# A change to a kernel

A Trainium2 kernel in Tile. Each change is traced through the code before it is run; then its result is given, and at the end why.

## The inputs

From the reference program:

~~~python
D_MODEL = 1024
BATCH = 1
SEQ = 1024
DEPTH = 2
GRID_W = 64
CTX_LEN = 256
HEAD = 64
D_RWKV = D_MODEL // 2
H_RWKV = D_RWKV // HEAD
D_CONV = D_MODEL // 4
D_FOUR = D_MODEL - D_RWKV - D_CONV
FOUR_GROUP = 64
G_FOUR = D_FOUR // FOUR_GROUP
LORA_W = 64
LORA_A = 64
LORA_G = 128
D_RWKV_IN = 3 * D_RWKV + 2 * LORA_W + 2 * LORA_A + LORA_G
RWKV_SPLITS = (D_RWKV, 2 * D_RWKV, 3 * D_RWKV, 3 * D_RWKV + LORA_W, 3 * D_RWKV + 2 * LORA_W,
               3 * D_RWKV + 2 * LORA_W + LORA_A, 3 * D_RWKV + 2 * LORA_W + 2 * LORA_A)
D_IN = D_RWKV_IN + 3 * D_CONV + D_FOUR
CONV_W = 3
N_GROUPS = 4
EXPERTS_PER_GROUP = 8
N_EXPERTS = N_GROUPS * EXPERTS_PER_GROUP
TOP_K = 2
D_EXPERT = D_MODEL // 2
MOE_BLOCK = 128
RMS_EPS = 1e-6
GN_EPS = 64e-5
kernel_name = "hybrid_rwkv7_shortconv_fourier_hmoe_dit"
_drawn_inputs = setup_inputs
def setup_inputs(seed: int = 0) -> dict:
    key = jax.random.key(seed)
    k = jax.random.split(key, 32)
    f32 = jnp.float32
    L, D = DEPTH, D_MODEL
    def nrm(i, shape, s):
        return jax.random.normal(k[i], shape, f32) * s
    return {
        "x": nrm(0, (BATCH, SEQ, D), 1.0),
        "c": nrm(1, (BATCH, D), 1.0),
        "ctx": nrm(2, (BATCH, CTX_LEN, D), 1.0),
        "c_ctx": nrm(3, (D,), 1.0),
        "ada_w": nrm(4, (L, D, 6 * D), 0.5 * D ** -0.5),
        "ada_b": nrm(5, (L, 6 * D), 0.02),
        "norm1_g": 1.0 + nrm(6, (L, D), 0.05),
        "norm2_g": 1.0 + nrm(7, (L, D), 0.05),
        "w_in": nrm(8, (L, D, D_IN), D ** -0.5),
        "mu_shift": jax.random.uniform(k[9], (L, D_RWKV_IN), f32),
        "decay_w0": jax.random.uniform(k[10], (L, 2, D_RWKV), f32, -6.0, -1.0),
        "decay_w2": nrm(11, (L, 2, LORA_W, D_RWKV), 0.5 * LORA_W ** -0.5),
        "iclr_a0": nrm(12, (L, 2, D_RWKV), 0.1),
        "iclr_a2": nrm(13, (L, 2, LORA_A, D_RWKV), 0.5 * LORA_A ** -0.5),
        "gate_g2": nrm(14, (L, LORA_G, D_RWKV), LORA_G ** -0.5),
        "k_k": 0.85 + nrm(15, (L, D_RWKV), 0.05),
        "k_a": 1.0 + nrm(16, (L, D_RWKV), 0.05),
        "r_k": nrm(17, (L, H_RWKV, HEAD), 0.1),
        "gn_w": 1.0 + nrm(18, (L, D_RWKV), 0.05),
        "gn_b": nrm(19, (L, D_RWKV), 0.02),
        "conv_w": nrm(20, (L, CONV_W, D_CONV), 0.5),
        "conv_gain": 1.0 + nrm(21, (L, D_CONV), 0.05),
        "four_gain": 1.0 + nrm(22, (L, D_FOUR), 0.05),
        "w_out": nrm(23, (L, D, D), D ** -0.5),
        "router_g_w": nrm(24, (L, D, N_GROUPS), D ** -0.5),
        "router_g_b": nrm(25, (L, N_GROUPS), 0.01),
        "router_e_w": nrm(26, (L, D, N_EXPERTS), D ** -0.5),
        "router_e_b": nrm(27, (L, N_EXPERTS), 0.01),
        "exp_gate": nrm(28, (L, N_EXPERTS, D, D_EXPERT), D ** -0.5),
        "exp_up": nrm(29, (L, N_EXPERTS, D, D_EXPERT), D ** -0.5),
        "exp_down": nrm(30, (L, N_EXPERTS, D_EXPERT, D), D_EXPERT ** -0.5),
        "final_g": 1.0 + nrm(31, (D,), 0.05),
    }
def setup_inputs(seed=0):
    import zlib
    import numpy as np
    out = dict(_drawn_inputs(seed))
    spreads = {}
    factors = {'decay_w2': 4.782,
     'iclr_a0': 5.141,
     'k_a': 2.698,
     'gn_w': 4.719,
     'gn_b': 7.865,
     'conv_gain': 3.537,
     'four_gain': 3.595,
     'router_g_b': 20.278,
     'router_e_b': 21.201,
     'norm2_g': 2.686}
    for name, (base, spread) in spreads.items():
        noise = np.random.default_rng([zlib.crc32(name.encode()), seed]).standard_normal(out[name].shape)
        drawn = base * np.exp(spread * noise) if base else spread * noise
        out[name] = __import__('jax').numpy.asarray(drawn.astype(out[name].dtype))
    for name, factor in factors.items():
        out[name] = (out[name] * factor).astype(out[name].dtype)
    return out
~~~

## The kernel

This version passes the check below. Parts that the changes do not touch are left out, as marked.

~~~python
import math
import numpy as np
from contextlib import nullcontext
import concourse.bass as bass
import concourse.tile as tile
import concourse.bacc as bacc
from concourse import mybir
F32 = mybir.dt.float32
F32R = mybir.dt.float32r
I32 = mybir.dt.int32
U32 = mybir.dt.uint32
AF = mybir.ActivationFunctionType
OP = mybir.AluOpType
AX = mybir.AxisListType
PSUM = bass.MemoryType.PSUM
DRAM = bass.MemoryType.DRAM
P = 128
D = 1024
L = 1024
LC = 256
T = L + LC
NT = T // P
KD = D // P
DEPTH = 2
# ... lines 25 to 28 left out
C = 64
NCH = T // C
CC = math.exp(-0.5)
EPS = 1e-6
# ... lines 33 to 40 stand in the diff
Q = 32 * C + 32
U_ = 2 * Q
VOFF = {}
_o = 0
for _n, _w in (("g1", 8), ("mu", 15), ("w0", 8), ("a0", 8), ("kk", 4), ("ka", 4), ("rk", 4), ("gnw", 4),
               ("gnb", 4), ("cw", 6), ("cg", 2), ("fg", 2), ("g2", 8), ("ab", 48)):
    VOFF[_n] = (_o, _w)
# ... lines 48 to 63 stand in the diff
        for ins, w in points:
            self.left += w * n / total
            first = True
            while self.cost is not None and self.left > self.cost / 2:
                self.left -= self.cost
                self.one(self.tc.issue_after(ins) if first else nullcontext())
                first = False
    def free(self, n=1e9, until=None):
        while self.cost is not None and n > 0 and not (until and until()):
            n -= self.cost
            self.one(nullcontext())
class K:
    def __init__(self, tc, a):
        self.tc, self.nc, self.a = tc, tc.nc, a
# ... lines 78 to 81 left out
        return self.sp.tile(shape, dt, name="ld", bufs=NL)
    def hl(self, shape, dt):
        return self.sp.tile(shape, dt, name="hl", bufs=NH)
    def wk(self, shape, dt):
        return self.sb.tile(shape, dt, name="wk", bufs=NW)
    def st(self, shape, dt):
        return self.sc.tile(shape, dt, name="st", bufs=NS)
    def xg(self):
        return self.sb.tile([P, D], F32, name="xg", bufs=3)
    def split(self, hi, lo, src, eng=None):
        nc = self.nc
        nc.scalar.activation(hi, src, AF.Copy)
        (eng or nc.vector).tensor_tensor(lo, src, hi.bitcast(F32), op=OP.subtract)
    def consts(self, pool):
        nc, a = self.nc, self.a
        self.ident = pool.tile([P, P], F32, name="ident")
# ... lines 98 to 105 left out
        self.hsel2 = pool.tile([P, 2], F32, name="hsel2")
# ... lines 107 to 126 left out
    def ada(self, cols, wt, bt, ps, dst=None):
        nc, a = self.nc, self.a
        st = {}
# ... lines 130 to 141 left out
        def work(k, ws):
            if k == 0:
                st["ps"] = ps()
            for q, p in enumerate(part):
                nc.tensor.matmul(st["ps"][p, :], self.cc[:, k, :], ws[q // 2][:, q % 2 * 512:q % 2 * 512 + 512],
                                 start=(k == 0), stop=(k == KD - 1))
            if k < KD - 1:
                return
            b = st["b"]
            for q, (p, (l, cs)) in enumerate(zip(part, half)):
                nc.vector.tensor_tensor(b[p, :], st["ps"][p, :], b[p, :], op=OP.add)
                if dst is None:
                    nc.sync.dma_start(self.mod[l][:, cs], b[p, :])
                    continue
                pt = ps()
                for j in range(4):
                    nc.tensor.matmul(pt[:, 2 * j:2 * j + 2], b[p, j * P:(j + 1) * P], self.ident[p, p], start=True,
                                     stop=True)
                nc.vector.tensor_copy(dst[:, 4 * q:4 * q + 4].rearrange("p q s -> p (q s)"), pt[:, :8])
        return [(lambda k=k: loads(k), lambda ws, k=k: work(k, ws)) for k in range(KD)]
    def norm_tile(self, xt, sp, n=D):
        nc = self.nc
        sq = sp.tile([P, n], F32, name="nrm_sq")
        ss = sp.tile([P, 1], F32, name="nrm_ss")
        nc.scalar.activation(sq, xt, AF.Square, accum_out=ss)
        sd = sp.tile([P, 1], F32, name="nrm_sd")
        nc.scalar.activation(sd, ss, AF.Sqrt, bias=self.eps[:, 0:1], scale=1.0 / n)
# ... lines 169 to 171 left out
    def begin(self, l):
        tc, nc = self.tc, self.nc
        self.hp = tc.alloc_tile_pool(name="hp", bufs=1, reuse_waits="tile")
        self.hh = self.hp.tile([P, KD, T], F32R, name="hh")
        self.hl_ = self.hp.tile([P, KD, T], F32R, name="hl")
        self.n1 = tc.alloc_tile_pool(name="n1", bufs=2, reuse_waits="tile")
        self.n1p = tc.alloc_tile_pool(name="n1p", bufs=2, space=PSUM, reuse_waits="tile")
        self.am = self.n1.tile([P, 8, 2], F32, name="am", bufs=1)
        self.vt = self.vts[l]
# ... lines 181 to 185 left out
        hp = self.hp
        wr = hp.tile([P, KD, P], F32, name="wr")
        self.nc.sync.dma_start(wr, self.a["w_in"][l, j])
        wh = hp.tile([P, KD, P], F32R, name="wh", bufs=2)
# ... lines 190 to 197 left out
    def norm1(self, t0, xs):
        nc = self.nc
        n, w = len(xs), 1 if t0 < 2 else 0
        for k in range(KD):
# ... lines 202 to 204 left out
            hf = self.n1.tile([P, 512], F32, name="hf", bufs=3)
            if k % 2:
                nc.scalar.activation(hf[:, :n * P], ps[:, :n * P], AF.Identity, bias=self.mc[:, k, w:w + 1],
                                     scale=self.am[:, k, w:w + 1])
# ... lines 209 to 211 left out
            sl = slice(t0 * P, (t0 + n) * P)
            self.split(self.hh[:, k, sl], self.hl_[:, k, sl], hf[:, :n * P], nc.gpsimd if k % 4 == 3 else None)
    def start(self, x):
        nc, tc = self.nc, self.tc
        self.begin(0)
        wp = tc.alloc_tile_pool(name="ad", bufs=2, side="right", reuse_waits="tile")
        pp = tc.alloc_tile_pool(name="adp", bufs=1, space=PSUM, reuse_waits="tile")
        w_a = lambda: wp.tile([P, 1024], F32, name="w", bufs=6)
        p_a = lambda: pp.tile([P, 512], F32, name="ps", bufs=2)
        b_a = lambda: wp.tile([P, 512], F32, name="b", bufs=2)
        mc = self.ada([(0, 0), (0, D)], w_a, b_a, p_a, self.mc)
        xs = []
        for t in range(NT):
            xt = wp.tile([P, D], F32, name="xt", bufs=NT)
            nc.sync.dma_start(xt, x[t * P:(t + 1) * P, :])
            r = self.norm_tile(xt, wp)
            nc.vector.tensor_scalar(xt, xt, r, None, op0=OP.mult)
            xs.append(xt)
            for loads, work in mc[t:t + 1]:
                work(loads())
        self.scales()
        for j in (12, 13):
            self.pre[j] = self.weights(0, j)
        for t0, n in ((0, 2), (2, 4), (6, 4)):
            self.norm1(t0, xs[t0:t0 + n])
        for cols in ([(0, 2 * D), (0, 3 * D)], [(0, 4 * D)]):
            for loads, work in self.ada(cols, w_a, b_a, p_a):
                work(loads())
        for p in (pp, wp):
            p.release()
        self.begun()
    def inproj(self, l, last):
        nc, tc, a = self.nc, self.tc, self.a
        t0_, ns = (2, 1) if last else (0, 2)
        tl = slice(t0_ * P, T)
        hh, hl = self.hh, self.hl_
# ... lines 248 to 254 stand in the diff
        nc.vector.tensor_scalar(oka, self.vec("ka", 0, 4), -1.0, 1.0, op0=OP.mult, op1=OP.add)
        wah = sp.tile([P, 2, 8], F32, name="wah")
        nc.vector.tensor_scalar(wah[:, 0], self.vec("w0", 0, 8), 0.5, None, op0=OP.mult)
        nc.vector.tensor_scalar(wah[:, 1], self.vec("a0", 0, 8), 0.5, None, op0=OP.mult)
        rst = un.tile([P, HT], F32, name="rst")
        nc.vector.memset(rst, 1.0)
        nc.vector.memset(rst.rearrange("q (u t) -> q u t", t=C)[:, :, 0:1], 0.0)
        msk = un.tile([P, 2, 2, P], F32, name="msk")
        nc.sync.dma_start(msk, a["amask"])
        w2 = un.tile([P, 512], F32, name="w2")
        a2 = un.tile([P, 512], F32, name="a2")
        nc.sync.dma_start(w2, a["decay_w2"][l])
        nc.sync.dma_start(a2, a["iclr_a2"][l])
        zs = sp.tile([P, T], F32, name="zs")
        nc.gpsimd.memset(zs, 0.0)
# ... lines 270 to 296 stand in the diff
            nc.sync.dma_start(sl[1:P:4, :, :-1], zl[1:P:4, :, 1:])
            nc.sync.dma_start(zs[2:P:4, LC + 64:], z[2:P:4, LC:T - 64])
            nc.sync.dma_start(zs[3:P:4, LC:T - 64], z[3:P:4, LC + 64:])
            if ctx:
# ... lines 301 to 304 left out
            ts = slice(0, T) if ctx else slice(LC, T)
            nc.scalar.activation(z[:, ts], z[:, ts], AF.Copy, scale=om[:, j:j + 1])
            nc.vector.scalar_tensor_tensor(z[:, ts], zs[:, ts], self.vec("mu", j), z[:, ts], op0=OP.mult, op1=OP.add)
            return z
# ... lines 309 to 323 stand in the diff
                n = 5
                ps = bank()
                for t in range(n):
                    for e in range(2):
                        nc.tensor.matmul(ps[64 * e:64 * e + 64, t * P:(t + 1) * P],
                                         inv[:, t0 + t, e:e + 1].to_broadcast([P, 64]), self.ident,
                                         start=True, stop=True)
                sl = slice(t0 * P, (t0 + n) * P)
                nc.vector.scalar_tensor_tensor(kk[:, sl], k[:, sl], self.vec("kk", p), ps[:, :n * P], op0=OP.mult,
                                               op1=OP.mult)
            return kk
        cv = lambda t, hf: t[:, hf * HT:(hf + 1) * HT].rearrange("q (c t) -> q c t", t=C)
        flat = lambda v: v.rearrange("q c t -> q (c t)")
        def gates(p, hf, d, lw, la):
            t0 = hf * HT
            hs = slice(64 * d, 64 * d + 64)
            sg = un.tile([P, HC, C], F32, name="sg")
            aa = un.tile([P, HC, C], F32, name="aa")
            for i, (w, src, dst) in enumerate(((w2, lw, sg), (a2, la, aa))):
                ps = bank().rearrange("q (h t) -> q h t", h=2)[:, :, :320]
# ... lines 344 to 350 stand in the diff
            rev = slice(None, None, -1) if d else slice(None)
            nc.vector.tensor_tensor_scan(flat(sg)[:, rev], rst, flat(sg)[:, rev], 0.0, op0=OP.mult, op1=OP.add)
            E = un.tile([P, HC, C], F32, name="E")
            Ei = un.tile([P, HC, C], F32, name="Ei")
            nc.scalar.activation(E, sg, AF.Exp, scale=-CC)
            nc.scalar.activation(Ei, sg, AF.Exp, scale=CC)
            return aa, E, Ei
        def factors(p, hf, d, r, k, kk, g, kds):
            aa, E, Ei = g
            rev = slice(None, None, -1) if d else slice(None)
            e0 = 0 if d else C - 1
            nc.vector.tensor_copy(self.wc[d][:, p, hf * HC:(hf + 1) * HC], E[:, :, e0])
            kd = un.tile([P, HC, C], F32, name="kd", bufs=2)
# ... lines 364 to 370 left out
            lo, hi = slice(0, 64), slice(64, 128)
# ... lines 372 to 382 left out
            if d == 1:
                nc.gpsimd.tensor_tensor(kds[0], kds[0], kds[1], op=OP.add)
                nc.gpsimd.tensor_tensor(kds[0], kds[0], cv(r, hf), op=OP.mult)
                nc.sync.dma_start(self.prD[p][:, hf * HT:(hf + 1) * HT], flat(kds[0]))
            return ar, bk
        def attn(p, hf, d, ar, bk):
            GR = ((0, 5), (5, 5))
            half = lambda e: slice(64 * e, 64 * e + 64)
            img = slice(hf * HC, (hf + 1) * HC)
            for e in range(2):
                h, o = half(e), half(1 - e)
                X = un.tile([P, 2, HC, C], F32, name="X", bufs=2)
                for c0, n in GR:
                    ps = bank()
                    pv = ps.rearrange("q (c s t) -> q c s t", s=2, t=C)[:, :n]
# ... lines 398 to 404 stand in the diff
                sn = "q s (n c) t -> q (s n) (c t)"
                for v, rows in ((ar[h], h), (X[o], o)):
                    nc.sync.dma_start(self.rlD[d][e][img, rows, p, :].rearrange("m q x -> q m x"),
                                      v.rearrange(sn, c=2))
                nc.sync.dma_start(self.abD[d][hf * 5:hf * 5 + 5, h, 1, p, :].rearrange("n q x -> q n x"),
                                  X[h, 1].rearrange("q (n c) t -> q n (c t)", c=2))
                m = (((p * 2 + hf) * 2 + d) * 2 + e) * HC
                nc.sync.dma_start(self.mats(self.gD, m, HC), X[h, 0])
            for c0, n in GR:
                ps = bank()
# ... lines 415 to 421 stand in the diff
                nc.sync.dma_start(self.btD[d][ch, :, p, :].rearrange("c q x -> q c x"), bt[:, :n])
        def inverse(u0, n, eng, tags=("gt", "tmp", "zt")):
            j0, n = u0 * 4 * HC, n * 4 * HC
            gt = un.tile([P, 32, 32], F32, name=tags[0])[:n]
            nc.sync.dma_start(gt, self.diag(self.gD, j0, n))
            nc.gpsimd.memset(gt.rearrange("q s t -> q (s t)")[:, 0:1024:33], 1.0)
            for j in range(30, 0, -1):
                w = 31 - j
                tmp = un.tile([P, 256], F32, name=tags[1])[:n]
# ... lines 431 to 434 left out
            xt = un.tile([P, 32, 32], F32, name=tags[2])[:n]
# ... lines 436 to 444 stand in the diff
            lo, hi = slice(0, 32), slice(32, 64)
            for e, (r, o) in enumerate(ro):
# ... lines 447 to 486 stand in the diff
                nc.vector.scalar_tensor_tensor(y[:, s0 + 1:s0 + n], z[:, s0:s0 + n - 1], self.vec("cw", i),
# ... lines 488 to 494 stand in the diff
            for y in ys:
                z = sp.tile([P, T], F32, name="r", bufs=2)
                nc.scalar.activation(z[:, tl], y[:, tl], AF.Square)
                sq.append(z)
            ps = bank()
            for t in range(t0_, NT):
                for i in range(2):
                    nc.tensor.matmul(ps[:, t:t + 1], sq[i][:, t * P:(t + 1) * P], self.ones[:, 0:1], start=(i == 0),
                                     stop=(i == 1))
            inv = sp.tile([P, NT, 2], F32, name="inv", bufs=2).rearrange("q t e -> q (t e)")[:, t0_:NT]
            nc.scalar.activation(inv, ps[:, t0_:NT], AF.Sqrt, bias=self.eps[:, 0:1], scale=1.0 / 256)
            nc.vector.reciprocal(inv, inv)
            for c0 in range(t0_, NT, 5):
                n = min(5, NT - c0)
                ps = bank()
                for t in range(n):
                    nc.tensor.matmul(ps[:, t * P:(t + 1) * P], inv[:, c0 - t0_ + t:c0 - t0_ + t + 1].to_broadcast([P, P]),
                                     self.ident, start=True, stop=True)
                sl = slice(c0 * P, (c0 + n) * P)
                for i in range(2):
                    nc.vector.scalar_tensor_tensor(ys[i][:, sl], ys[i][:, sl], self.vec("cg", i), ps[:, :n * P],
                                                   op0=OP.mult, op1=OP.mult)
# ... lines 517 to 524 stand in the diff
                h = n // 2
                fw, bw = f[:, s0 + 1:s0 + h], f[:, s0 + n - 1:s0 + h:-1]
# ... lines 527 to 531 left out
            nt = 4 if last else 5
            xc = sp.tile([P, 5, 2, P], F32, name="v")
            for t0 in range(0, nt, 4):
                ps = bank()
                n = min(4, nt - t0)
                for t in range(n):
                    for q, src in enumerate((pe, po)):
                        nc.tensor.matmul(ps[:, (2 * t + q) * P:(2 * t + q + 1) * P], src[:, (t0 + t) * P:(t0 + t + 1) * P],
                                         cs_[0][:, q * P:(q + 1) * P], start=True, stop=True)
                nc.scalar.activation(xc[:, t0:t0 + n].rearrange("q t s c -> q (t s c)"), ps[:, :256 * n], AF.Copy)
# ... lines 542 to 547 left out
            nc.scalar.activation(xe[:, :ns].rearrange("q s c -> q (s c)"), ps[0:1, :P * ns], AF.Copy)
            nc.scalar.dma_start(self.xeD[:, :ns, i * P:(i + 1) * P], xe[:, :ns])
        def gate():
            zo = yield from shifted(14, "v", 1, not last)
# ... lines 552 to 588 stand in the diff
            if hf == 0 and d == 0:
                kk = heads(p, rks[p][1], invs[p])
# ... lines 591 to 618 stand in the diff
        xcs, st = [], {}
        def first():
# ... lines 621 to 625 left out
            st["xe"] = xe = sp.tile([1, 2, 256], F32, name="xe", bufs=1)
            nc.sync.dma_start(xe[:, :ns], self.xeD[:, :ns])
            st["alt"] = sp.tile([P, 2], F32, name="alt", bufs=1)
            nc.sync.dma_start(st["alt"], a["alt_c"])
            st["altr"] = sp.tile([1, 2, P], F32, name="altr", bufs=1)
            nc.sync.dma_start(st["altr"], a["alt_r"])
        def finish(ps_u, v, m, n=2):
# ... lines 633 to 639 left out
            sq = sp.tile([P, 256], F32, name="RH", bufs=2)
# ... lines 641 to 649 left out
        def middle(_):
# ... lines 651 to 662 left out
            st["mid"] = mid = sp.tile([P, 2, 2], F32, name="mid", bufs=1)
            for i in range(2):
                nc.vector.tensor_scalar(mid[:, :ns, i], ps[:, :ns, i], self.vec("fg", i), None, op0=OP.mult)
        SEGS = ((LC, L, (0, 1, 2, 3), "dft_l"), (0, LC, (4,), "dft_c"))
# ... lines 667 to 671 left out
        def rows(s, lt, dt):
            s0, N, tiles, _ = SEGS[s]
# ... lines 674 to 687 left out
            last = lt == n - 1
# ... lines 689 to 695 left out
            if last:
                nc.vector.tensor_copy(fz[:, 1, :, 0], mid[:, s])
            t0 = s0 + lt * P
            nc.sync.dma_start(self.oT[6:8, :, t0:t0 + P].rearrange("i q t -> q i t"), fz[:, 0, :, :P])
            f = 0 if last else 1
# ... lines 701 to 704 left out
    def fill(self, work):
        ready = []
        for i in range(len(work)):
# ... lines 708 to 713 stand in the diff
    @staticmethod
    def diag(t, b, n):
        return bass.AP(tensor=t.tensor, offset=t.offset + b * Q, ap=[[Q, n], [C, 32], [1, 32]])
    def scan(self, l, last):
        nc, a = self.nc, self.a
        sp, pp = self.sc, self.scp
# ... lines 720 to 726 left out
        def load(d, n):
# ... lines 728 to 730 left out
            for e in range(2):
                RL = ld([P, 2, 4, 2, C], F32)
# ... lines 733 to 736 left out
            AB = ld([P, 2, 4, 2, C], F32)
            nc.sync.dma_start(AB.rearrange("q s p c t -> q (s p c t)"), self.abD[d][hg].rearrange("q s p x -> q (s p x)"))
            ABs[d, n] = AB
            BT = ld([P, 2, 4, 2, C], F32)
# ... lines 741 to 745 left out
        def values(d, n):
            VS = self.st([P, 2, 2, 4, C], F32)
            VSs[d, n] = VS
            t0 = 2 * seq[d][n] * C
            for e in range(2):
                nc.sync.dma_start(VS[half(1 - e), :, e].rearrange("q c p d -> q c (p d)"),
                                  self.vE[e][t0:t0 + 2 * C, :].rearrange("(c q) d -> q c d", q=C))
        def step(d, n, i):
            RL, BT, AB = RLs[d, n], BTs[d, n], ABs[d, n]
# ... lines 755 to 757 left out
            VS = VSs[d, n]
            RS = pp.tile([P, 2, 4, C], F32, name="pR", bufs=2)
            YU = pp.tile([P, 2, 4, C], F32, name="pU", bufs=2)
            for p in range(4):
                for e in range(2):
                    mm = nc.tensor.matmul(RS[half(e), 0, p, :], RL[e][:, 0, p, c, :], VS[:, c, e, p, :],
                                          start=(p == 0), stop=True, skip_group_check=True)
            if read:
                for p in range(4):
                    for e in range(2):
                        mm = nc.tensor.matmul(YU[half(e), 0, p, :], RL[e][:, 1, p, c, :], VS[:, c, e, p, :],
                                              start=(p == 0), stop=False, skip_group_check=True)
            self.pace.point(mm, W_SCAN[0])
            RH = sp.tile([P, 4, C], F32, name="RH", bufs=2)
            nc.scalar.activation(RH, RS[:, 0], AF.Copy)
            for p in range(4):
                for e in range(2):
                    h = half(e)
                    mm = nc.tensor.matmul(YU[h, 1, p, :], AB[h, 0, p, c, :], RH[h, p, :],
# ... lines 777 to 781 left out
            if nxt is not None:
                for p in range(4):
                    for e in range(2):
                        mm = nc.tensor.matmul(RS[half(e), 1, p, :], BT[:, c, p, e, :], VS[:, c, e, p, :],
# ... lines 786 to 793 left out
            if read:
# ... lines 795 to 800 left out
                nc.scalar.activation(yt, YU[:, 0], AF.Copy)
# ... lines 802 to 807 left out
        for n in range(10):
            if n + 1 < 10:
                for d in range(2):
                    load(d, n + 1)
# ... lines 812 to 817 stand in the diff
        g2 = sp.tile([P, 512], F32, name="g2", bufs=1)
        nc.sync.dma_start(g2, a["gate_g2"][l])
        blk = sp.tile([P, 4, P], F32, name="blk", bufs=1)
        nc.vector.memset(blk, 0.0)
        for h in range(2):
            for p in range(4):
                hs = slice(64 * h, 64 * h + 64)
                nc.vector.tensor_scalar(blk[hs, p, hs], self.ones[hs, 0:64], self.vec("rk", p)[hs], None, op0=OP.mult)
        def readout(t):
            tk = slice(t * P, (t + 1) * P)
            bufs = [self.ld([P, 2, 512], F32) for _ in range(2)]
# ... lines 829 to 861 left out
            for p in range(4):
                nc.scalar.activation(o[:, p, :], ps[:, p, :], AF.Identity, bias=self.vec("gnb", p),
                                     scale=self.vec("gnw", p))
# ... lines 865 to 871 left out
    def outproj(self, l, last, xin, xmid, hx, readout, route):
        nc, a = self.nc, self.a
        sp, pp = self.sp, self.pp
# ... lines 875 to 896 left out
        def project(t, ot, md):
            tk = slice(t * P, (t + 1) * P)
            oo = [self.wk([P, KD, P], F32R) for _ in range(2)]
            self.split(oo[0], oo[1], ot, nc.gpsimd)
            xt = self.ld([P, D], F32)
            nc.sync.dma_start(xt, xin[tk, :])
            m = self.wk([P, D], F32)
            for n in range(2):
                fs = slice(n * 512, (n + 1) * 512)
                ps = pp.tile([P, 512], F32, name="pA", bufs=2)
                for k in range(KD):
                    for i, (o, w_) in enumerate(((0, 0), (0, 1), (1, 0))):
                        nc.tensor.matmul(ps, oo[o][:, k, :], w[k][w_][:, fs], start=(k == 0 and i == 0),
                                         stop=(k == KD - 1 and i == 2))
                nc.vector.tensor_tensor(m[:, fs], ps, md[0][:, fs], op=OP.mult)
                nc.vector.tensor_tensor(xt[:, fs], xt[:, fs], m[:, fs], op=OP.add)
            nc.sync.dma_start(xmid[tk, :], xt)
            ss = sp.tile([P, 1], F32, name="mean", bufs=2)
            nc.scalar.activation(m, xt, AF.Square, accum_out=ss)
            r = sp.tile([P, 1], F32, name="var", bufs=2)
            nc.scalar.activation(r, ss, AF.Sqrt, bias=self.eps[:, 0:1], scale=1.0 / D)
            nc.vector.reciprocal(r, r)
            nc.vector.scalar_tensor_tensor(m, xt, r, md[2], op0=OP.mult, op1=OP.mult)
            nc.gpsimd.tensor_tensor(m, m, md[1], op=OP.add)
            nc.sync.dma_start(hx[tk, :], m)
            return m
# ... lines 923 to 943 left out
        ots, md, prev = {}, None, None
# ... lines 945 to 968 left out
        sp, pp = self.sp, self.pp
# ... lines 970 to 1123 left out
        sp, pp = self.sp, self.pp
# ... lines 1125 to 1199 left out
        for _ in x.load:
# ... lines 1201 to 1238 left out
    def combine(self, l, last, xmid, yb, R, xout, xts):
        nc, a = self.nc, self.a
        sp, sb = self.n1, self.sb
# ... lines 1242 to 1249 left out
        xs, t0 = [], 2 if last else 0
        for t in range(2 if last else 0, NT):
# ... lines 1252 to 1279 left out
            if t % 2:
                self.norm1(t0, xs)
                t0, xs = t + 1, []
# ... lines 1283 to 1288 left out
    I = {k: np.asarray(v) for k, v in inputs.items()}
# ... lines 1290 to 1322 left out
    I = {k: np.asarray(v) for k, v in inputs.items()}
# ... lines 1324 to 1337 left out
    I = {k: np.asarray(v) for k, v in inputs.items()}
# ... lines 1339 to 1349 left out
def trace(tc, a, out):
# ... lines 1351 to 1357 left out
    k.abD = [dram(f"abD{d}", [NCH // 2, P, 2, 4, 2 * C]) for d in range(2)]
    k.btD = [dram(f"btD{d}", [NCH, P, 4, P]) for d in range(2)]
    k.prD, k.vT = dram("prD", [4, P, T]), dram("vT", [4, P, T])
    k.vE = [dram(f"vE{e}", [T, 256]) for e in range(2)]
# ... lines 1362 to 1371 left out
    cp = tc.alloc_tile_pool(name="const", bufs=1)
    k.consts(cp)
    vts = []
    for l in range(DEPTH):
        vts.append(cp.tile([P, NV], F32, name=f"vt{l}"))
# ... lines 1377 to 1379 left out
    R = {"gate": cp.tile([P, NT, 2], F32, name="gate"), "gat": cp.tile([P, nb], I32, name="gat"),
# ... lines 1381 to 1383 left out
    for l in range(DEPTH):
        last = l == DEPTH - 1
# ... lines 1386 to 1397 stand in the diff
        k.outproj(l, last, xs[l], xmid, hx, readout, route)
        primary()
        xts = k.experts(l, hx, yb, R, finish, xmid, 2 if last else 0)
        k.scp.release()
        k.pp.release()
        k.sp.release()
        if last:
            k.n1 = tc.alloc_tile_pool(name="n1", bufs=2, reuse_waits="tile")
        else:
            k.begin(l + 1)
        k.combine(l, last, xmid, yb, R, out if last else xs[1], xts)
        if last:
# ... lines 1410 to 1428 left out
~~~

## The check

Each version is built for the chip and then run in the instruction-level simulator with its race detector on. The run must end, and the outputs must be finite and agree with the reference within bounds. A version can fail by a data race, a semaphore race, a deadlock, NaN or inf, wrong values, a read of memory that it has not written, or a refusal by the build. The simulator fills memory that was never written with NaN and refuses most reads of bytes that still belong to an earlier tile. Tile gives a tile its slot at its first write; tiles of one tag take their slots in the order in which the code first writes them, while other ready work may be reordered; a deadlock over slots is found when the kernel is built. The race detector takes semaphore waits and drains, with what follows from them, as order. Queue order serves between TensorE's matmuls and transposes, except in the row-tile case below; on another engine it does not order a compute instruction's write after an earlier compute instruction's read, whatever the distance. It also counts as data races, when nothing orders them, two engines on one PSUM bank and 32-partition quadrant, reads included; two matmuls from different row tiles of one tiling mode into one bank and quadrant; and two Pool instructions in which different Q7 cores both read or both write the same 16 partitions, the cores being counted from each operand's start partition. A wait on an engine's compute instruction covers its earlier compute instructions. Most reads of SBUF or PSUM bytes last written under another tensor's name are refused, padding included.

## Change 1, to the kernel above

~~~diff
--- before.py
+++ after.py
@@ -33,8 +33,8 @@
 GN_EPS = 64e-5
 NCK = [(0, 256), (256, 512), (768, 512)]
 SEG = [(0, LC), (LC, L)]
-W_GATE, W_ATTN, W_MERGE = (4, 16), 4, [3] * 12 + [8, 40, 12, 20]
-Q_FIRST, Q_UNIT, Q_TAIL, Q_SCAN = 60, 42, 200, 250
+W_GATE, W_ATTN, W_MERGE = (4, 16), 4, 3
+Q_FIRST, Q_UNIT, Q_TAIL, Q_SCAN, Q_LATE = 60, (40, 32), (40, 20), 8, 50
 W_SCAN = (3, 3, 4)
 NL, NH, NW, N2, NS = 14, 16, 9, 2, 14
 HT, HC = T // 2, NCH // 2
@@ -48,16 +48,28 @@
     _o += _w
 NV = _o
 class Pace:
-    def __init__(self, tc, stream):
-        self.tc, self.stream, self.points, self.left = tc, stream, [], 0.0
+    def __init__(self, tc):
+        self.tc, self.points, self.left, self.later, self.last = tc, [], 0.0, [], None
+        self.open = False
+    def start(self, stream):
+        self.stream = stream
         self.cost = next(stream)
     def point(self, mm, weight):
         self.points.append((mm.ins, weight))
+    def defer(self, n, fn):
+        self.later.append([n, fn])
+    def after(self):
+        return self.tc.issue_after(self.last)
     def one(self, ctx):
+        cost = self.cost
         try:
             self.cost = self.stream.send(ctx)
         except StopIteration:
             self.cost = None
+        for x in self.later:
+            x[0] -= cost
+        while self.later and not self.open and (self.cost is None or self.later[0][0] <= 0):
+            self.later.pop(0)[1]()
     def feed(self, n):
         points, self.points = self.points, []
         total = sum(w for _, w in points)
@@ -248,7 +260,9 @@
         sp = tc.alloc_tile_pool(name="ip", bufs=1, reuse_waits="tile")
         un = tc.alloc_tile_pool(name="un", bufs=1, side="right", reuse_waits="tile")
         pp = tc.alloc_tile_pool(name="ipp", bufs=1, space=PSUM, reuse_waits="tile")
+        qp = tc.alloc_tile_pool(name="ipq", bufs=1, space=PSUM, reuse_waits="tile")
         up = tc.alloc_tile_pool(name="unp", bufs=1, space=PSUM, side="right", reuse_waits="tile")
+        pace = Pace(tc)
         om = sp.tile([P, 15], F32, name="om")
         nc.vector.tensor_scalar(om, self.vec("mu", 0, 15), -1.0, 1.0, op0=OP.mult, op1=OP.add)
         oka = sp.tile([P, 4], F32, name="oka")
@@ -270,27 +284,34 @@
         bk_ = [up, 2]
         def bank():
             return bk_[0].tile([P, 1024], F32, name="ps1", bufs=bk_[1])
-        def project(j, ctx=True):
+        def project(j, use, ctx=True):
             wh, wl = self.pre.pop(j) if j in self.pre else self.weights(l, j)
-            out = []
             for c0, n in NCK if ctx else NCK[1:]:
-                ps = pp.tile([P, 512], F32, name="pb", bufs=2)
+                ps = None
                 for k in range(KD):
                     for i, (w, h) in enumerate(((wh, hh), (wh, hl), (wl, hh))):
                         with (yield n / 512):
-                            nc.tensor.matmul(ps[:, :n], w[:, k, :], h[:, k, c0:c0 + n], start=(k == 0 and i == 0),
-                                             stop=(k == KD - 1 and i == 2))
-                out.append((ps[:, :n], c0, n))
-            return out
-        def evac(dst, pieces, scale=1.0):
-            for ps, c0, n in pieces:
-                nc.scalar.activation(dst[:, c0:c0 + n], ps, AF.Copy, scale=scale)
-        def times(dst, pieces):
-            for ps, c0, n in pieces:
-                nc.vector.tensor_tensor(dst[:, c0:c0 + n], dst[:, c0:c0 + n], ps, op=OP.mult)
+                            if ps is None:
+                                ps = pp.tile([P, 512], F32, name="pb", bufs=2)
+                                pace.open = True
+                            mm = nc.tensor.matmul(ps[:, :n], w[:, k, :], h[:, k, c0:c0 + n], start=(k == 0 and i == 0),
+                                                  stop=(k == KD - 1 and i == 2))
+                        pace.last = mm.ins
+                use(ps[:, :n], slice(c0, c0 + n))
+                pace.open = False
+        def evac(new):
+            dst = []
+            def use(ps, sl):
+                if not dst:
+                    dst.append(new())
+                nc.scalar.activation(dst[0][:, sl], ps, AF.Copy)
+            return dst, use
+        def times(dst):
+            return lambda ps, sl: nc.vector.tensor_tensor(dst[:, sl], dst[:, sl], ps, op=OP.mult)
         def shifted(j, name, bufs=1, ctx=True):
-            z = (un if name == "la" else sp).tile([P, T], F32, name=name, bufs=bufs)
-            evac(z, (yield from project(j, ctx)))
+            dst, use = evac(lambda: (un if name == "la" else sp).tile([P, T], F32, name=name, bufs=bufs))
+            yield from project(j, use, ctx)
+            z = dst[0]
             zl = z[:, LC:].rearrange("p (r c) -> p r c", c=64)
             sl = zs[:, LC:].rearrange("p (r c) -> p r c", c=64)
             nc.sync.dma_start(sl[0:P:4, :, 1:], zl[0:P:4, :, :-1])
@@ -309,15 +330,19 @@
         def norms(p, k):
             sq = sp.tile([P, T], F32, name="v")
             nc.scalar.activation(sq, k, AF.Square, scale=self.vec("kk", p))
-            ps = pp.tile([P, 512], F32, name="pb", bufs=2)
-            for t in range(NT):
-                nc.tensor.matmul(ps[:, 2 * t:2 * t + 2], sq[:, t * P:(t + 1) * P], self.hsel2, start=True, stop=True)
-            inv = sp.tile([P, NT, 2], F32, name="inv", bufs=2)
-            invf = inv.rearrange("q t e -> q (t e)")
-            nc.scalar.activation(invf, ps[:, :2 * NT], AF.Sqrt)
-            nc.vector.tensor_scalar(invf, invf, 1e-12, None, op0=OP.max)
-            nc.vector.reciprocal(invf, invf)
-            return inv
+            def late():
+                ps = pp.tile([P, 512], F32, name="pb", bufs=2)
+                for t in range(NT):
+                    with pace.after() if t == 0 else nullcontext():
+                        nc.tensor.matmul(ps[:, 2 * t:2 * t + 2], sq[:, t * P:(t + 1) * P], self.hsel2, start=True,
+                                         stop=True)
+                inv = sp.tile([P, NT, 2], F32, name="inv", bufs=2)
+                invf = inv.rearrange("q t e -> q (t e)")
+                nc.scalar.activation(invf, ps[:, :2 * NT], AF.Sqrt)
+                nc.vector.tensor_scalar(invf, invf, 1e-12, None, op0=OP.max)
+                nc.vector.reciprocal(invf, invf)
+                invs.append(inv)
+            pace.defer(Q_LATE, late)
         def heads(p, k, inv):
             kk = un.tile([P, T], F32, name="kk")
             for t0 in range(0, NT, 5):
@@ -344,7 +369,7 @@
                 for q in range(2):
                     mm = nc.tensor.matmul(ps[:, q], w[hs, p * P:(p + 1) * P],
                                           src[hs, t0 + 320 * q:t0 + 320 * (q + 1)], start=True, stop=True)
-                self.pace.point(mm, W_GATE[i])
+                pace.point(mm, W_GATE[i])
                 nc.scalar.activation(flat(dst).rearrange("q (h t) -> q h t", h=2), ps, AF.Tanh,
                                      bias=wah[:, i, 4 * d + p:4 * d + p + 1], scale=0.5)
                 nc.vector.tensor_scalar(dst, dst, 0.5, 0.5, op0=OP.mult, op1=OP.add)
@@ -398,7 +423,7 @@
                     for c in range(n):
                         mm = nc.tensor.matmul(pv[:, c], bk[h, c0 + c].rearrange("q s t -> q (s t)"), ar[h, :, c0 + c, :],
                                               start=True, stop=True)
-                    self.pace.point(mm, W_ATTN)
+                    pace.point(mm, W_ATTN)
                     mv = msk[:, d, e].rearrange("q (s t) -> q s t", s=2)
                     nc.vector.tensor_tensor(X[:, :, c0:c0 + n].rearrange("q s c t -> q c s t"), pv,
                                             mv[:, None].to_broadcast([P, n, 2, C]), op=OP.mult)
@@ -415,7 +440,7 @@
                 for c in range(n):
                     mm = nc.tensor.transpose(ps[:, c * P:(c + 1) * P], bk[:, c0 + c].rearrange("q s t -> q (s t)"),
                                              self.ident)
-                self.pace.point(mm, W_ATTN)
+                pace.point(mm, W_ATTN)
                 bt = un.tile([P, 5, P], F32, name="bt", bufs=2)
                 nc.scalar.activation(bt[:, :n].rearrange("q c t -> q (c t)"), ps[:, :n * P], AF.Copy)
                 ch = slice(hf * HC + c0, hf * HC + c0 + n)
@@ -436,9 +461,9 @@
             nc.scalar.activation(xt, gt.rearrange("q i a -> q a i"), AF.Copy)
             nc.sync.dma_start(self.diag(self.xD, j0, n), xt)
             nc.sync.dma_start(self.diag(self.gD, j0, n), gt)
-        def merge(u, tag, psum=None):
+        def merge(u, new):
             p, hf, d = units[u]
-            mt = un.tile([P, 1024], F32, name=tag[0], bufs=tag[1])
+            mt = new()
             AM = mt[:, :HC * C].rearrange("q (u t) -> q u t", t=C)
             XP = mt[:, HC * C:HC * C + HC * 32].rearrange("q (u t) -> q u t", t=32)
             ro = [(slice(64 * e, 64 * e + 32), slice(64 * e + 32, 64 * e + 64)) for e in range(2)]
@@ -447,40 +472,48 @@
                 m = (2 * u + e) * HC
                 nc.sync.dma_start(AM[64 * e:64 * e + 64], self.mats(self.gD, m, HC))
                 nc.sync.dma_start(XP[r], self.mats(self.xD, m, HC)[lo, :, lo])
-            for st in range(2):
-                pq = (psum or up.tile)([P, 512], F32, name="pq", bufs=2)[:, :HC * 32].rearrange("q (u t) -> q u t", t=32)
-                for c in range(HC):
-                    for r, o in ro:
+            def work(ctx):
+                for st in range(2):
+                    pq = qp.tile([P, 512], F32, name="pq", bufs=2)[:, :HC * 32].rearrange("q (u t) -> q u t", t=32)
+                    for c in range(HC):
+                        for r, o in ro:
+                            with ctx:
+                                if st == 0:
+                                    mm = nc.tensor.matmul(pq[o, c, :], AM[r, c, hi], XP[r, c, :], start=True, stop=True)
+                                else:
+                                    mm = nc.tensor.matmul(pq[r, c, :], XP[o, c, :], AM[o, c, hi], start=True, stop=True)
+                            ctx = nullcontext()
+                    pace.point(mm, W_MERGE)
+                    for e, (r, o) in enumerate(ro):
                         if st == 0:
-                            mm = nc.tensor.matmul(pq[o, c, :], AM[r, c, hi], XP[r, c, :], start=True, stop=True)
+                            nc.scalar.activation(XP[o], pq[o], AF.Copy)
                         else:
-                            mm = nc.tensor.matmul(pq[r, c, :], XP[o, c, :], AM[o, c, hi], start=True, stop=True)
-                self.pace.point(mm, W_MERGE[u])
-                for e, (r, o) in enumerate(ro):
-                    if st == 0:
-                        nc.scalar.activation(XP[o], pq[o], AF.Copy)
-                    else:
-                        nc.scalar.activation(AM[r, :, hi], pq[r], AF.Copy)
-            nc.scalar.dma_start(self.abD[d][hf * 5:hf * 5 + 5, :, 0, p, :].rearrange("n q x -> q n x"),
-                              AM.rearrange("q (n c) t -> q n (c t)", c=2))
+                            nc.scalar.activation(AM[r, :, hi], pq[r], AF.Copy)
+                nc.sync.dma_start(self.abD[d][hf * 5:hf * 5 + 5, :, 0, p, :].rearrange("n q x -> q n x"),
+                                  AM.rearrange("q (n c) t -> q n (c t)", c=2))
+            return work
         def values(p):
             zo = yield from shifted(8 + p, "v")
             nc.sync.dma_start(self.vT[p], zo)
-            for t0 in range(0, NT, 4):
-                n = min(4, NT - t0)
-                ps = pp.tile([P, 512], F32, name="pb", bufs=2).rearrange("q (t e d) -> q t e d", e=2, d=C)
-                for t in range(n):
-                    nc.tensor.transpose(ps[:, t].rearrange("q e d -> q (e d)"), zo[:, (t0 + t) * P:(t0 + t + 1) * P],
-                                        self.ident)
-                vt = un.tile([P, 4, 2, C], F32, name="bt", bufs=2)
-                nc.scalar.activation(vt[:, :n], ps[:, :n], AF.Copy)
-                for e in range(2):
-                    nc.sync.dma_start(self.vE[e][t0 * P:(t0 + n) * P, p * C:(p + 1) * C].rearrange("(t q) d -> q t d", q=P),
-                                      vt[:, :n, e, :])
+            def late():
+                for t0 in range(0, NT, 4):
+                    n = min(4, NT - t0)
+                    ps = pp.tile([P, 512], F32, name="pb", bufs=2).rearrange("q (t e d) -> q t e d", e=2, d=C)
+                    for t in range(n):
+                        with pace.after() if t == 0 else nullcontext():
+                            nc.tensor.transpose(ps[:, t].rearrange("q e d -> q (e d)"),
+                                                zo[:, (t0 + t) * P:(t0 + t + 1) * P], self.ident)
+                    vt = un.tile([P, 4, 2, C], F32, name="bt", bufs=2)
+                    nc.scalar.activation(vt[:, :n], ps[:, :n], AF.Copy)
+                    for e in range(2):
+                        nc.sync.dma_start(self.vE[e][t0 * P:(t0 + n) * P, p * C:(p + 1) * C].rearrange(
+                            "(t q) d -> q t d", q=P), vt[:, :n, e, :])
+            pace.defer(Q_LATE, late)
         def conv(i):
-            z = sp.tile([P, T], F32, name="r", bufs=2)
-            evac(z, (yield from project(17 + i, not last)))
-            times(z, (yield from project(19 + i, not last)))
+            dst, use = evac(lambda: sp.tile([P, T], F32, name="r", bufs=2))
+            yield from project(17 + i, use, not last)
+            z = dst[0]
+            yield from project(19 + i, times(z), not last)
             y = sp.tile([P, T], F32, name="k", bufs=2)
             nc.vector.tensor_scalar(y[:, tl], z[:, tl], self.vec("cw", 2 + i), None, op0=OP.mult)
             for s0, n in SEG[1:] if last else SEG:
@@ -488,7 +521,7 @@
                                                y[:, s0 + 1:s0 + n], op0=OP.mult, op1=OP.add)
                 nc.vector.scalar_tensor_tensor(y[:, s0:s0 + n - 1], z[:, s0 + 1:s0 + n], self.vec("cw", 4 + i),
                                                y[:, s0:s0 + n - 1], op0=OP.mult, op1=OP.add)
-            times(y, (yield from project(15 + i, not last)))
+            yield from project(15 + i, times(y), not last)
             return y
         def conv_norm(ys):
             sq = []
@@ -517,8 +550,9 @@
             for i in range(2):
                 nc.sync.dma_start(self.oT[4 + i][:, tl], ys[i][:, tl])
         def fourier(i):
-            f = sp.tile([P, T], F32, name="lw")
-            evac(f, (yield from project(21 + i, not last)))
+            dst, use = evac(lambda: sp.tile([P, T], F32, name="lw"))
+            yield from project(21 + i, use, not last)
+            f = dst[0]
             pe = sp.tile([P, T], F32, name="k", bufs=2)
             po = sp.tile([P, T], F32, name="k", bufs=2)
             for s, (s0, n, o) in enumerate(((LC, L, 0), (0, LC, 512))[:ns]):
@@ -552,37 +586,39 @@
             nc.scalar.activation(zo, zo, AF.Sigmoid)
             nc.sync.dma_start(self.lgT, zo)
         cs_, rks, invs = [], [], []
-        def keys(p):
+        def streams(p):
             r = yield from shifted(p, "r", 2, not last)
+            yield from values(p)
             k = yield from shifted(p + 4, "k", 2)
             rks.append((r, k))
-            invs.append(norms(p, k))
+            norms(p, k)
         def stream():
             lw.append((yield from shifted(12, "lw")))
             nc.scalar.activation(lw[0], lw[0], AF.Tanh)
             lw.append((yield from shifted(13, "la")))
-            yield from values(0)
-            yield from keys(0)
-            for p in range(1, 4):
-                yield from keys(p)
-                yield from values(p)
+            for p in range(4):
+                yield from streams(p)
+            ys = [(yield from conv(0))]
             yield from gate()
-            ys = []
-            for i in range(2):
-                ys.append((yield from conv(i)))
+            ys.append((yield from conv(1)))
             conv_norm(ys)
             cs_.append(sp.tile([P, T], F32, name="zs"))
             nc.sync.dma_start(cs_[0][:, :256], a["dft_ch"])
             for i in range(2):
                 yield from fourier(i)
         lw = []
-        pace = self.pace = Pace(tc, stream())
+        self.pace = pace
+        units = [(p, hf, d) for p in range(4) for hf in range(2) for d in range(2)]
+        pace.start(stream())
         pace.free(until=lambda: invs)
         pace.free(Q_FIRST)
-        units = [(p, hf, d) for p in range(4) for hf in range(2) for d in range(2)]
-        prev = None
+        zt = lambda: un.tile([P, 1024], F32, name="zt")
+        x2 = lambda: un.tile([P, 1024], F32, name="X", bufs=2)
+        prev, merging = None, None
         for u, (p, hf, d) in enumerate(units):
             pace.free(until=lambda: len(invs) > p)
+            if merging:
+                merging(pace.after())
             g = gates(p, hf, d, *lw)
             if prev is not None:
                 attn(*prev)
@@ -591,28 +627,44 @@
             if d == 0:
                 kds = []
             prev = (p, hf, d) + factors(p, hf, d, *rks[p], kk, g, kds)
-            if u in (6, 9, 12, 14):
-                for i in range(3):
-                    merge((6, 9, 12, 14).index(u) * 3 + i, ("zt", 1))
+            if u >= 6:
+                merging = merge(u - 6, zt)
             if u in (3, 6, 9, 12):
                 inverse(u - 3, 3, nc.gpsimd)
             if u == 14:
                 inverse(12, 2, nc.gpsimd)
-            pace.feed(Q_UNIT)
+            pace.feed(Q_UNIT[last])
+        merging(pace.after())
         attn(*prev)
         inverse(14, 2, nc.vector, ("ar", "sg", "zt"))
-        for u in (12, 13, 14, 15):
-            merge(u, ("X", 2))
-        pace.feed(Q_TAIL)
+        mg = [merge(12, x2), merge(13, x2), merge(11, zt)]
+        pace.feed(Q_TAIL[0])
+        for m in mg:
+            m(pace.after())
+        mg = [merge(10, x2)]
+        pace.feed(Q_TAIL[1])
+        mg[0](pace.after())
+        pace.points = []
         up.release()
         un.release()
         def beside():
+            v = lambda: sp.tile([P, T], F32, name="lw")
+            pace.feed(Q_SCAN)
+            yield
+            for u in (15, 14):
+                m = merge(u, v)
+                for k in range(2):
+                    pace.feed(Q_SCAN)
+                    yield
+                m(pace.after())
+            qp.release()
             bk_[:] = [tc.alloc_tile_pool(name="ips", bufs=1, space=PSUM, reuse_waits="tile"), 1]
-            pace.feed(Q_SCAN)
-            pace.free()
+            while pace.cost is not None:
+                pace.feed(Q_SCAN)
+                yield
             for p_ in (bk_[0], pp, sp, self.hp):
                 p_.release()
-        return beside
+        return beside()
     def fourier2(self, last, sp, pp):
         nc, a = self.nc, self.a
         ns, nt = (1, 4) if last else (2, 5)
@@ -708,6 +760,7 @@
             while len(ready) <= min(i + 1, len(work) - 1):
                 ready.append(work[len(ready)][0]())
             work[i][1](ready[i])
+            yield
     @staticmethod
     def mats(t, m, n):
         return bass.AP(tensor=t.tensor, offset=t.offset + m * U_, ap=[[C, C], [U_, n], [1, C]])
@@ -812,6 +865,7 @@
             for i in range(2):
                 for d in range(2):
                     step(d, n, i)
+                    yield
     def reader(self, l):
         nc, a = self.nc, self.a
         sp, pp = self.sp, self.scp
@@ -1386,12 +1440,19 @@
         beside = k.inproj(l, last)
         k.sc = tc.alloc_tile_pool(name="sc", bufs=2, side="right", reuse_waits="tile")
         k.scp = tc.alloc_tile_pool(name="scp", bufs=1, space=PSUM, side="right", reuse_waits="tile")
-        k.scan(l, last)
-        beside()
-        k.sp = tc.alloc_tile_pool(name="w", bufs=2, reuse_waits="tile")
-        k.pp = tc.alloc_tile_pool(name="wp", bufs=1, space=PSUM, reuse_waits="tile")
-        readout = k.reader(l)
-        k.fill(k.fourier2(last, k.sp, k.pp))
+        fill = None
+        for _ in k.scan(l, last):
+            if fill is None:
+                if next(beside, True) is None:
+                    continue
+                k.sp = tc.alloc_tile_pool(name="w", bufs=2, reuse_waits="tile")
+                k.pp = tc.alloc_tile_pool(name="wp", bufs=1, space=PSUM, reuse_waits="tile")
+                readout = k.reader(l)
+                fill = k.fill(k.fourier2(last, k.sp, k.pp))
+            next(fill, None)
+        assert fill is not None
+        for _ in fill:
+            pass
         k.sc.release()
         k.sb = tc.alloc_tile_pool(name="v", bufs=2, side="right", reuse_waits="tile")
         route, primary, finish = k.router(last, R)
~~~

### Trace

1. Hunks in diff order.
- Constants: `W_MERGE` becomes a scalar, `Q_UNIT` and `Q_TAIL` become pairs, `Q_SCAN` is 8, `Q_LATE` is 50.
- `Pace`: a separate `start`, a `later` FIFO, an `open` flag, `last`, `after`.
- `inproj`: new PSUM pool `ipq`; `pace` is built early.
- `project/evac/times/shifted`: each PSUM piece `pb` is consumed at once; the destination is created at the first piece.
- `norms` after its Square, and the transposes of `values`, become deferred functions.
- `merge`: loads first, returns `work`; tag `pq` moves from `up` to `qp`; the store moves from the scalar to the sync queue.
- `stream`: order r, v, k per p; the gate goes between the convs.
- Unit loop: one merge per unit; the tail merges 12, 13, 11, 10; `beside` becomes a generator that merges 15 and 14 in tag `lw`.
- `fill` and `scan` become generators; `trace` interleaves them.

2. PSUM. `pb` has 2 banks, `pq` [P,512] fp32 x 2 has 2, and `ps1` [P,1024] x 2 has 4: 8 of 8. After `up.release()`, `pR` x 2 and `pU` x 2 take 4, with `pb` 2 and `pq` 2. After `qp.release()`, `ips` takes 2. Releases are stack-ordered on the left: `qp` above `pp`, then `ips` above `pp`. This closes for the printed tags.

3. Stream length in units of n/512, 24 matmuls per piece. A full project costs 12+24+24 = 60; without context it costs 48. Layer 0: 120 + 4*180 + 180 + 60 + 180 + 120 = 1380. Last layer: 120 + 4*168 + 144 + 48 + 144 + 96 = 1224.

4. Deferral. `defer(Q_LATE, late)` after `values(0)` in layer 0: 50, less 1 in the same `one`, then k's pieces. The count passes zero inside k's third piece, where `pace.open` is true, so it runs when that piece ends. In that same `send`, `norms` has already emitted `nc.scalar.activation(sq, k, AF.Square, ...)` into tag `v`, one slot, while `zo`, also `v`, is still to be read by the transposes. Does this deadlock? The Square waits for `zo`'s release. The transposes need `zo`, `pb` slots and k's last matmul. Those `pb` slots are emptied into k and `vt`, never into `sq`. So the transposes are ready work that goes ahead; no cycle.

5. Mirror case in the last layer: `norms` defers 49, r(p+1) takes 48, and the first piece of `values(p+1)` is evacuated into a new `v` before the late reads of `sq`. That piece's `pb` is stuck until `sq` is released. The late `ps` takes the other `pb`, which was evacuated into r. Its matmuls depend only on `sq` and the piece's matmuls. `sq` is then released. This closes because `pb` has `bufs=2`.

6. `invs` order. The FIFO runs each p's `values` late, then its `norms` late, so `invs` stays in order of p. Layer 0: invs[0] at 360, then `Q_FIRST` to 420; 40 per unit gives 580 at u=4, against invs[1] at 540; invs[2] at 720 against 740; invs[3] at 900, and `free(until=...)` covers any shortfall. In the last layer that same `free` pulls the stream forward at u=8 and u=12.

7. Ring `r`, two slots. r(3) starts at 660; its first evacuation waits for r(1), last read in unit 7. At u=7 `merging(pace.after())` waits on a stream matmul near 700, in r(3)'s third piece, which needs the first piece's `pb`, so it waits on unit 7's `factors`, emitted later. Does unit 7 need that merge? Its gates use `ps1`, `sg` and `aa`; its `attn` uses `X` and `bt`; none is `zt` or `pq`. heads(2) needs invs[2], but only at unit 8. conv(0)'s `z` waits for r(2), through unit 11, before heads(3) at unit 12. conv(1)'s `z` waits for r(3), unit 15, at about 1092, in the tail. Each wait points at an earlier-needed unit; no cycle.

8. Tag `bt`, shared by `attn` and the late `vt`. The late of values(3) is emitted near 840, around u=10, and needs r(3) and k(3), hence unit 7. Attn after u=10 may wait for it; unit 7 does not. It closes.

9. Tag `zt`, one slot. At u=6 the order is merge(0), then `inverse(3,3)`'s `xt`, while merge(0)'s `work` is emitted at u=7. `xt` waits; merge(0)'s loads read xD of unit 0, written by the inverse at u=3. Merge u-6 at u=9 reads unit 3 (inverse at u=6), at u=12 unit 6 (u=9), at u=15 unit 9 (u=12). Tail: 12 and 13 come from the inverse at u=14, 11 and 10 from u=12. Every source is written first. `X` holds 12 and 13; 10 takes a slot after 12's work, which is emitted before it. The merge order covers 0..9, 12, 13, 11, 10, 15, 14: sixteen units, none twice.

10. Tag `lw` in `beside`. `lw[0]` is last read by unit 15's gates. The stream also writes `lw` in `fourier`. Would an `f` be open across merge 15? Layer 0 position: 420 + 16*40 + 60 = 1120, plus 8 at the first `next`: 1128, inside conv(1), 1080–1260. Last layer: about 980 + 60 + 8 = 1048, inside 984–1128. Merge 14's work comes about 40 units later, still before `fourier`. `mt` needs 640+320 = 960 of 1280 columns. The same positions put `conv_norm`'s `bank()` (1260; 1128) after `bk_` becomes `ips`, and the late `bt` of values(3) before `un.release()`.

11. Does the scan read `abD` before merges 15 and 14 store it? 15 is (p=3, hf=1, d=1); 14 is (3,1,0). `load(d, n + 1)` opens trip n, and each trip has 4 yields. Next #1 feeds; #2 emits merge(15)'s loads; #3 feeds; #4 runs its work and store. Trip n=1 then emits the loads for n=2. So 15 is in time if direction 1 first enters chunks 10..19 at n=2, and 14, whose work runs at #6, is in time for direction 0's group 5, loaded at trip 4. `seq` is left out. A direction 1 that starts at group 9 would read too early; one that does the two context groups first is exactly met. The merge order 12, 13, 11, 10, 15, 14 fits the second. Not settled by printed lines.

12. Cycle through the scan: load n=2 waits for merge 15, whose matmul follows a stream matmul, which follows a point of trip 0. Trip 0 does not need load n=2. It closes.

13. Ending. Layer 0 has 1380-1120 = 260 left, or 33 feeds of 8, before 40 yields are spent; the last layer needs 23. `assert fill is not None` holds. `next(beside, True) is None` separates a yield from exhaustion. `fourier2` then uses `k.sp` and `k.pp`, allocated after `ips`, `pp`, `sp` and `hp` are released; `xeD` and the folded data were traced earlier. `inproj` has no yield of its own, so it still returns normally. The remaining `fill` drains before `k.sc.release()`.

14. Engine rules. The `merge` matmuls keep their operands: in each stage the two row tiles write different quadrants, and the two stages take separate `pq` tiles. The store on sync depends on the ACT copies through Tile. No new Pool instruction appears.

15. Weighing. No certain fault was found. The riskiest access is the scan's `abD` load against merge 15, closed by the fourth `next(beside, True)` preceding trip 1's `load(d, n + 1)`, given the context-first order. Slot cycles in `v`, `r` and `zt` come second; each was followed to ready work. The forecast is a pass.

Verdict before the run: it passes the check (chance of passing: 75 in 100).

### Result

The version passed the check.

## Why change 1 passed

A near version deadlocked:

~~~text
DeadlockException: Deadlock detected!
Tile zs_6940 (needed by I-6941, InstDMACopy from kernel.py::601) is waiting for a slot of tag 'zs' (without tag= or offset=, a tile's tag is its name) of pool 'ip' (bufs=1); all of that tag's slots are held by zs_708.
Tile v_1612 (needed by I-1613, InstActivation from kernel.py::327) is waiting for a slot of tag 'v' (without tag= or offset=, a tile's tag is its name) of pool 'ip' (bufs=1); all of that tag's slots are held by v_1480.
Tile wr_2637 (needed by I-2638, InstDMACopy from kernel.py::199) is waiting for a slot of tag 'wr' (without tag= or offset=, a tile's tag is its name) of pool 'hp' (bufs=1); all of that tag's slots are held by wr_2247.
[cut]
~~~

From that version to this one (the hunks that bear on the fault; 4 others are left out):

~~~diff
--- before.py
+++ after.py
@@ -326,14 +331,17 @@
             sq = sp.tile([P, T], F32, name="v")
             nc.scalar.activation(sq, k, AF.Square, scale=self.vec("kk", p))
-            ps = pp.tile([P, 512], F32, name="pb", bufs=2)
-            for t in range(NT):
-                with pace.after() if t == 0 else nullcontext():
-                    nc.tensor.matmul(ps[:, 2 * t:2 * t + 2], sq[:, t * P:(t + 1) * P], self.hsel2, start=True, stop=True)
-            inv = sp.tile([P, NT, 2], F32, name="inv", bufs=2)
-            invf = inv.rearrange("q t e -> q (t e)")
-            nc.scalar.activation(invf, ps[:, :2 * NT], AF.Sqrt)
-            nc.vector.tensor_scalar(invf, invf, 1e-12, None, op0=OP.max)
-            nc.vector.reciprocal(invf, invf)
-            return inv
+            def late():
+                ps = pp.tile([P, 512], F32, name="pb", bufs=2)
+                for t in range(NT):
+                    with pace.after() if t == 0 else nullcontext():
+                        nc.tensor.matmul(ps[:, 2 * t:2 * t + 2], sq[:, t * P:(t + 1) * P], self.hsel2, start=True,
+                                         stop=True)
+                inv = sp.tile([P, NT, 2], F32, name="inv", bufs=2)
+                invf = inv.rearrange("q t e -> q (t e)")
+                nc.scalar.activation(invf, ps[:, :2 * NT], AF.Sqrt)
+                nc.vector.tensor_scalar(invf, invf, 1e-12, None, op0=OP.max)
+                nc.vector.reciprocal(invf, invf)
+                invs.append(inv)
+            pace.defer(Q_LATE, late)
         def heads(p, k, inv):
             kk = un.tile([P, T], F32, name="kk")
@@ -579,22 +587,19 @@
             nc.sync.dma_start(self.lgT, zo)
         cs_, rks, invs = [], [], []
-        def keys(p):
+        def streams(p):
             r = yield from shifted(p, "r", 2, not last)
+            yield from values(p)
             k = yield from shifted(p + 4, "k", 2)
             rks.append((r, k))
-            pace.defer(Q_LATE, lambda: invs.append(norms(p, k)))
+            norms(p, k)
         def stream():
             lw.append((yield from shifted(12, "lw")))
             nc.scalar.activation(lw[0], lw[0], AF.Tanh)
             lw.append((yield from shifted(13, "la")))
-            yield from values(0)
-            yield from keys(0)
-            for p in range(1, 4):
-                yield from keys(p)
-                yield from values(p)
+            for p in range(4):
+                yield from streams(p)
+            ys = [(yield from conv(0))]
             yield from gate()
-            ys = []
-            for i in range(2):
-                ys.append((yield from conv(i)))
+            ys.append((yield from conv(1)))
             conv_norm(ys)
             cs_.append(sp.tile([P, T], F32, name="zs"))
~~~

The tightest place is the one-slot tag `v` in pool `ip`, shared by `zo` of `values` and `sq` of `norms`, together with the two `pb` slots.

In the near version, `pace.defer(Q_LATE, lambda: invs.append(norms(p, k)))` postpones the Square too. For p >= 1, `values(p)` follows `keys(p)`, so 50 units later its 60-unit projection is already in its third piece and `zo` holds `v`. The message agrees: `v_1612`, needed by the InstActivation (by its place in the file, the Square), waits on `v_1480`, likely the `zo` of `values(1)`. The norm's `ps` then precedes the transposes' `ps` in `pb`. Tile first writes a tag's tiles in code order, so the transposes wait for the norm's matmul, that for the Square, and the Square for `zo`, which only the transposes release. The `wr` and `zs` waits are likely consequences.

This version has `yield from values(p)` ahead of k, the Square emitted at once, and only `late` deferred. The FIFO `later` runs the transposes before the norm's matmuls, so `pb` follows the order of `v`. In the last layer `late` fires after only one piece of the next `zo`, with a second `pb` free. `open` alone would leave that cycle (not run).

On a chip. No chip run of this version is shown, and a pass in the simulator leaves that open.

The trace in hindsight. Steps 4 and 5 decided it, following the cycle through `v` and `pb`. Step 10 is false in "about 980 + 60 + 8 = 1048". invs[3] arrives at 792 + 48 + 24 = 864, four feeds of 32 give 992, and the sum is 1060, still inside 984–1128. Step 13 is false in "the last layer needs 23": 1224 - 1052 = 172 remain, so 22 feeds of 8. Step 7 overstates one wait: by then the other slot of `r` belongs to conv(0)'s `z`, which is last read before conv(1) starts, so conv(1)'s `z` need not wait for r(3); its conclusion stands. Step 11 rested on the left-out `seq`. The pass settles that no load of the rows of `abD` that merges 15 and 14 store came before those stores, and that the waits of steps 7, 8, 9 and 12 close.

To carry over. When work is deferred past other users of a one-slot tag, check that the tiles of that tag and of the PSUM tag that drains them are first written in the same order, counting where the deferral fires.
